# A change to a kernel

A Trainium2 kernel in raw Bass. Each change is traced through the code before it is run; then its result is given, and at the end why.

## The inputs

From the reference program:

~~~python
D_MODEL = 1024
BATCH = 1
SEQ = 512
DEPTH = 1
CHUNK = 64
QBLK = 128
N_MIXERS = 4
N_MEM = 256
ATT_HEADS = 16
ATT_HD = D_MODEL // ATT_HEADS
ML_HEADS = 4
ML_DK = D_MODEL // 2 // ML_HEADS
ML_DV = D_MODEL // ML_HEADS
GLA_HEADS = 4
GLA_DK = D_MODEL // 2 // GLA_HEADS
GLA_DV = D_MODEL // GLA_HEADS
GLA_RANK = 16
GLA_TAU = 16.0
XA_HEADS = 4
XA_HD = D_MODEL // XA_HEADS
D_FF = 2816
CONV_W = 3
DN_ALPHA = (2.0 * DEPTH) ** 0.25
DN_BETA = (8.0 * DEPTH) ** -0.25
LN_EPS = 1e-5
RMS_EPS = 1e-6
FOX_F_BIAS = 2.0
ML_F_BIAS = 3.0
SB_IN = 3 * D_MODEL
FOX_IN = 3 * D_MODEL + ATT_HEADS
ML_WIDTHS = [ML_HEADS * ML_DK, ML_HEADS * ML_DK, ML_HEADS * ML_DV, ML_HEADS * ML_DV, ML_HEADS, ML_HEADS]
GLA_WIDTHS = [GLA_HEADS * GLA_DK, GLA_HEADS * GLA_DK, GLA_HEADS * GLA_DV, GLA_HEADS * GLA_DV, GLA_RANK]
F32 = jnp.float32
HEAD_A = 64
N_HEADS_A = 8
C_A = N_HEADS_A * HEAD_A
R_DECAY = 64
R_ICLR = 64
R_VRES = 32
GN_EPS = HEAD_A * 1e-5
C_B = 512
C_C = 512
N_POOL_GROUPS = 4
def setup_inputs(seed=0):
    out = dict(first_inputs(seed))
    for name, value in second_inputs(seed + 1).items():
        if name != "x":
            out[name + "_2"] = value
    return out
def setup_inputs(seed=0):
    import zlib
    import numpy as np
    out = dict(_drawn_inputs(seed))
    spreads = {}
    factors = {'ffn_conv_b': 4.148,
     'rwkv_w_up_2': 28.766,
     'rwkv_a0_2': 4.333,
     'rwkv_k_k_2': 13.595,
     'rwkv_gn_b_2': 7.606,
     'rwkv_k_a_2': 2.693}
    for name, (base, spread) in spreads.items():
        noise = np.random.default_rng([zlib.crc32(name.encode()), seed]).standard_normal(out[name].shape)
        drawn = base * np.exp(spread * noise) if base else spread * noise
        out[name] = __import__('jax').numpy.asarray(drawn.astype(out[name].dtype))
    for name, factor in factors.items():
        out[name] = (out[name] * factor).astype(out[name].dtype)
    return out
~~~

## The kernel

This version passes the check below. Parts that the changes do not touch are left out, as marked.

~~~python
import numpy as np
from contextlib import ExitStack
import concourse.bass as bass
from concourse import mybir
F32 = mybir.dt.float32
F32R = mybir.dt.float32r
ALU = mybir.AluOpType
ACT = mybir.ActivationFunctionType
P = 128
SEQ = 512
MEM = 256
D = 1024
# ... lines 13 to 19 left out
CA = 4
# ... lines 21 to 28 left out
UNIT = 8 * P
SCRATCH = 1024
STAGE_UNITS = [("sb", 38), ("wo", 8), ("mem", 2), ("xq", 8), ("xo", 8), ("up", 44), ("down", 24),
               ("rwkv", 17), ("conv", 16), ("pool", 8), ("branch", 36), ("out", 8)]
U0, _u = {}, 0
for _name, _n in STAGE_UNITS:
    U0[_name] = _u
    _u += _n
UNITS = _u
UNITS_OF = dict(STAGE_UNITS)
DOWN_UNITS = 3
RING = 4
AHEAD = 3
# ... lines 42 to 47 left out
UP_TURN = UP_BANKS * AHEAD
# ... lines 49 to 76 left out
QB = KB // 2
# ... lines 78 to 80 left out
def build_block(nc, w, xT, memT, vec, const, small, pool_count, outT):
    ctx = ExitStack()
    with ctx:
# ... lines 84 to 211 left out
        t_hi = [at(f"t_hi{n}", [P, QB, HS], hi, F32R) for n, (hi, lo) in enumerate(T_AT)]
        t_lo = [at(f"t_lo{n}", [P, QB, HS], lo, F32R) for n, (hi, lo) in enumerate(T_AT)]
        t_val = [at(f"t_val{n}", [P, QB, HS], lo) for n, (hi, lo) in enumerate(T_AT)]
# ... lines 215 to 218 left out
        gates = at("gates", [P, 4, SEQ], A0 + 80)
        bt = at("bt", [P, 4, SEQ], 105.5)
        outs = at("outs", [P, 2, KB, SEQ // 2], 48)
        ps = ctx.enter_context(nc.psum_tensor("ps", [P, 8, 512], F32))
# ... lines 223 to 265 left out
        whi_made = sem("whi_made")
        wlo_made = sem("wlo_made")
        unit_done = sem("unit_done")
        evac = sem("evac")
# ... lines 270 to 277 left out
        EV0 = {}
        n_ev = 0
        for name, n in (("sb", 38), ("wo", 0), ("mem", 2), ("xq", 8), ("xo", 0), ("up", 44), ("down", 0),
                        ("rwkv", 17), ("conv", 16), ("pool", 8), ("branch", 24), ("out", 9)):
            EV0[name] = n_ev
            n_ev += n
        CREDIT = 2
# ... lines 285 to 407 left out
        br_taken_s = sem("br_taken")
# ... lines 409 to 414 left out
        t_lo_s = sem("t_lo")
        st_sum_s = sem("st_sum")
        st_hi_s = sem("st_hi")
        st_lo_s = sem("st_lo")
        st_done_s = sem("st_done")
        st_copy_s = sem("st_copy")
        st_out_s = sem("st_out")
# ... lines 422 to 427 left out
        def _(sp):
# ... lines 429 to 439 left out
            with sp.Fori(1, U0["xo"] // RING + 1) as i:
                for j in range(RING):
                    sp.wait_ge(unit_done, RING * i + (j - RING + CREDIT + 1))
                    sp.dma_start(stage[:, j, :], w[RING * i + j]).then_inc(landed[j], 16)
            for j in range(RING):
                u, extra = U0["xo"] + RING + j, U0["up"] + j
                sp.wait_ge(unit_done, u - RING + CREDIT + 1)
# ... lines 447 to 449 left out
            for u in range(U0["up"] + RING, U0["up"] + 2 * RING):
                sp.wait_ge(unit_done, u - 2 * RING + CREDIT + 1)
                sp.dma_start(stage[:, u % RING, :], w[u]).then_inc(landed[u % RING], 16)
            with sp.Fori(U0["up"] // RING + 2, U0["rwkv"] // RING) as i:
                for j in range(RING):
                    sp.wait_ge(unit_done, RING * i + (j - RING + CREDIT + 1))
                    sp.dma_start(stage[:, j, :], w[RING * i + j]).then_inc(landed[j], 16)
            for u in range(U0["rwkv"], U0["rwkv"] + 2 * RING):
                if u in EXTRA:
                    sp.wait_ge(unit_done, U0["rwkv"] + CREDIT)
                    sp.dma_start(unit_stage(u), w[u]).then_inc(extra_in[EXTRA.index(u) % EXTRA_PLACES], 16)
                else:
                    sp.wait_ge(unit_done, u - RING + CREDIT + 1)
                    sp.dma_start(stage[:, u % RING, :], w[u]).then_inc(landed[u % RING], 16)
            with sp.Fori(U0["rwkv"] // RING + 2, UNITS // RING) as i:
                for j in range(RING):
                    sp.wait_ge(unit_done, RING * i + (j - RING + CREDIT + 1))
                    sp.dma_start(stage[:, j, :], w[RING * i + j]).then_inc(landed[j], 16)
            for u in range(UNITS // RING * RING, UNITS):
                sp.wait_ge(unit_done, u - RING + CREDIT + 1)
                sp.dma_start(stage[:, u % RING, :], w[u]).then_inc(landed[u % RING], 16)
            def send(half, first, n):
                sp.dma_start(outT[:, half, first:first + n, :], outs[:, half, first:first + n, :]).then_inc(out_sent, 16)
# ... lines 473 to 478 left out
            sp.wait_ge(evac, EV0["out"] + KB + 1 + CREDIT + 3)
# ... lines 480 to 482 left out
            sp.wait_ge(evac, EV0["out"] + KB + 1 + CREDIT + 5)
# ... lines 484 to 489 left out
        def _(pe):
            pe.sem_inc(unit_done, CREDIT)
            def product(out, u, slot, hi, lo, ready=None, blocks=8, k0=0, last_k=None, done=True, between=None):
                pe.wait_ge(wlo_made, 2 * u + 1)
                for k in range(blocks):
                    if k == 4:
                        pe.wait_ge(wlo_made, 2 * u + 2)
                    if between is not None and k in between:
                        between[k]()
                    if ready is not None:
                        pe.wait_ge(*ready(k))
                    if slot is None:
                        wh, wl = unit_hi(u)[:, k * P:(k + 1) * P], unit_lo(u)[:, k * P:(k + 1) * P]
                    else:
                        wh, wl = w_hi[:, slot, k * P:(k + 1) * P], w_lo[:, slot, k * P:(k + 1) * P]
                    first = k0 + k == 0
                    end = k0 + k == (blocks - 1 if last_k is None else last_k)
                    pe.matmul(out, wl, hi(k), start=first, stop=False)
                    pe.matmul(out, wh, lo(k), start=False, stop=False)
                    mm = pe.matmul(out, wh, hi(k), start=False, stop=end)
                if done:
                    mm.then_inc(unit_done, 1)
            def two_products(u, hi, lo, hi_ready, lo_ready, order=None, ahead=None, turn=0):
# ... lines 513 to 515 left out
                def low(at_n):
# ... lines 517 to 521 left out
                    if k == KB - 1:
                        mm.then_inc(unit_done, 1)
# ... lines 524 to 537 left out
            def x_rows(k):
                return x_hi[:, k, :]
            def x_rows_lo(k):
# ... lines 541 to 551 left out
            def first_x_lo(u, k):
                pe.wait_ge(x_split, [k0 <= k < k1 for k0, k1 in X_PIECES].index(True) + 1)
                mm = pe.matmul(ps[:, 1 - u, :], w_hi[:, u, k * P:(k + 1) * P], x_lo[:, k, :], start=False, stop=(k == KB - 1))
                if k == KB - 1:
                    mm.then_inc(unit_done, 1)
# ... lines 557 to 578 left out
            def mem_product(u, bank, at=MEM, between=None):
                product(ps[:, bank, at:at + MEM], u, u % RING, lambda k: m_hi[:, k, :], lambda k: m_lo[:, k, :], between=between)
# ... lines 581 to 637 left out
            def pair(g):
                u = PAIR_UNIT[g]
                both_scores(g)
                product(ps[:, 0, :], u, u % RING, x_rows, x_rows_lo)
                if g:
                    pe.wait_ge(sb_o, g)
                product(ps[:, 1, :], u + 1, (u + 1) % RING, x_rows, x_rows_lo)
# ... lines 645 to 659 left out
                product(ps[:, 0, :], u + 3, (u + 3) % RING, x_rows, x_rows_lo,
# ... lines 661 to 675 left out
            product(ps[:, 0, :], U0["wo"] - 1, (U0["wo"] - 1) % RING, x_rows, x_rows_lo)
# ... lines 677 to 680 left out
            def tiles(n, hi, lo, hi_ready, lo_ready, order=None, ahead=None, evacuated=True):
                if evacuated:
                    pe.wait_ge(evac, EV0[n] + CREDIT)
# ... lines 684 to 690 left out
            def last_halves(hi, lo):
                u = U0["out"] + KB - 1
                pe.wait_ge(evac, KB - 1 + (EV0["out"] + CREDIT - 1))
                pe.wait_ge(wlo_made, 2 * u + 2)
                for half in range(2):
# ... lines 696 to 704 left out
                    mm.then_inc(unit_done if half else half_tile_s, 1)
                half_sums(1)
                for half in range(2):
                    if half:
                        pe.wait_ge(evac, KB + 1 + (EV0["out"] + CREDIT))
# ... lines 710 to 720 left out
            def tile(n, t, hi, lo, between=None):
                u = U0[n] + t
                if n == "out":
                    pe.wait_ge(evac, t + (EV0[n] + CREDIT - 1))
                elif t != 2:
                    pe.wait_ge(y_made, t + (BEFORE["y_made"][n] + CREDIT - 1))
                product(ps[:, 6 if t == 2 and n != "out" else (u + (n == "wo")) % 2, :], u, u % RING, hi, lo, between=between)
# ... lines 728 to 738 left out
            def xa_scores(h):
                if h >= 1:
                    pe.wait_ge(xa_exp, NS * h)
                pe.wait_ge(evac, EV0["xq"] + CREDIT + 2 * h + 2)
# ... lines 743 to 775 left out
            for h in range(XA_HEADS):
                if h == 0:
                    two_products(U0["xq"], x_rows, x_rows_lo, lambda k: (xhi_made, k + 1 + BEFORE["xhi_made"]["wo"]),
                             lambda k: (x_ready, k + 1 + BEFORE["x_ready"]["wo"]))
                for d in range(2 if h else 0):
                    u = U0["xq"] + 2 * h + d
                    pe.wait_ge(evac, EV0["xq"] + 2 * h + d + CREDIT - 1)
                    product(ps[:, u % 2, :], u, u % RING, x_rows, x_rows_lo)
# ... lines 784 to 793 left out
            def xo_half(t, half, between):
# ... lines 795 to 804 left out
                mm.then_inc(unit_done if half else half_tile_s, 1)
            pe.wait_ge(evac, EV0["xo"] + CREDIT)
# ... lines 807 to 816 left out
            def halves(u0, banks, key, half, order, ahead):
                first_n = {n: order.index((n, k)) for n, k in reversed(order)}
                first_k = {k: order.index((n, k)) for n, k in reversed(order)}
                def low(at_n):
# ... lines 821 to 825 left out
                    if half and k == KB - 1:
                        mm.then_inc(unit_done, 1)
# ... lines 828 to 847 left out
            pe.wait_ge(evac, EV0["up"] + CREDIT)
# ... lines 849 to 854 left out
            for l in range(UP_HALVES, UP_BANKS):
                product(ps[:, l, :], U0["up"] + l, (U0["up"] + l) % RING, x_rows, x_rows_lo)
            def up_product(t, i=0):
                pe.wait_ge(ff_conv, UP_TURN * i + (t + 1))
                product(ps[:, t % UP_BANKS, :], UP_TURN * i + (U0["up"] + t), (U0["up"] + t) % RING, x_rows, x_rows_lo)
# ... lines 860 to 864 left out
            def down_tile(t, u, bank, first=False, between=None):
                for c in range(DOWN_UNITS):
                    product(ps[:, bank, :], u + c, (u + c) % RING,
                            lambda k: f_hi[:, 8 * c + k, :], lambda k: f_lo[:, 8 * c + k, :],
                            (lambda k: (ff_made, 8 * c + k + 3)) if first else None,
# ... lines 870 to 872 left out
            down_tile(0, U0["down"], 0, first=True)
            pe.wait_ge(ff_conv, UP_BANKS + 2 * FFB)
            pe.wait_ge(evac, EV0["down"] + CREDIT)
# ... lines 876 to 896 left out
            def down_half(half):
                for c in range(DOWN_UNITS):
# ... lines 899 to 910 left out
                    if half:
                        mm.then_inc(unit_done, 1)
# ... lines 913 to 919 left out
            def shifted(t0, n):
                for t in range(t0, t0 + n):
# ... lines 922 to 925 left out
                    product(ps[:, bank, :], b, None, x_rows, x_rows_lo)
            FIRST = [(0, 0), (0, 1), (0, 2), (1, 0), (1, 1), (1, 2)] + [(n, k) for k in range(3, KB) for n in range(2)] +                 [(n, k) for n in range(2, 5) for k in range(KB)]
            SECOND = [(n, k) for k in range(4) for n in range(5)] + [(n, k) for n in range(5) for k in range(4, KB)]
            pe.wait_ge(evac, EV0["rwkv"] + CREDIT)
# ... lines 930 to 1159 left out
            def conv_blocks(j, k0, k1):
                u = U0["conv"] + j
                if j >= 4 and k0 == 0:
                    pe.wait_ge(evac, EV0["conv"] + j - 3 + CREDIT)
# ... lines 1164 to 1171 left out
                if k1 == KB:
                    mm.then_inc(unit_done, 1)
# ... lines 1174 to 1205 left out
            def mix(j):
                pe.wait_ge(pl_pooled_s, j + 1)
                if j >= 2:
                    pe.wait_ge(pl_out_s, j - 1)
                pe.matmul(ps[:, 2 + j % 2, :], w_small[:, 1, j * P:(j + 1) * P], pld[:, j % 2, :],
                          start=True, stop=True).then_inc(pl_mm_s, 1)
            pe.wait_ge(gn_v_s, 1)
            for j in range(CA):
                for c in range(2):
                    b = U0["pool"] + 2 * j + c
                    pe.wait_ge(evac, EV0["pool"] + 2 * j + c + CREDIT - 1)
                    product(ps[:, b % 2, :], b, b % RING, x_rows, x_rows_lo)
                if j:
                    mix(j - 1)
            def seventh(out, wh, wl, hi, lo, start=False):
                for k in range(QB):
                    cols = slice(k * P, (k + 1) * P)
                    pe.matmul(out, wl[:, cols], hi(k), start=start and k == 0, stop=False, skip_group_check=True)
                    pe.matmul(out, wh[:, cols], lo(k), start=False, stop=False, skip_group_check=True)
                    mm = pe.matmul(out, wh[:, cols], hi(k), start=False, stop=(k == QB - 1), skip_group_check=True)
                return mm
            def x_quarter(r, c):
                return lambda k: x_hi[:, QB * r + k, HALF[c]], lambda k: x_lo[:, QB * r + k, HALF[c]]
            def t_quarter(n):
                return lambda k: t_hi[n][:, k, :], lambda k: t_lo[n][:, k, :]
            def gate_pair(p, b, i=0, first=False):
                left, right = (slice(0, UNIT // 2), slice(UNIT // 2, UNIT))
                hi0, lo0, hi1, lo1 = (t[:, (b + d) % RING, :] for d in range(2) for t in (w_hi, w_lo))
# ... lines 1234 to 1249 stand in the diff
                pe.wait_ge(wlo_made, 24 * i + (2 * b + 3))
                seventh(A, hi0[:, right], lo0[:, right], *x_quarter(1, 0), start=True).then_inc(unit_done, 1)
                pe.wait_ge(st_lo_s, 12 * i + (3 * p + 2))
                pe.wait_ge(st_copy_s, 12 * i + (3 * p + 1))
                n = s_place(1, p)
                seventh(B, s_hi[n], s_lo[n], *t_quarter(1)).then_inc(st_done_s, 1)
                pe.wait_ge(st_lo_s, 12 * i + (3 * p + 3))
                pe.wait_ge(st_copy_s, 12 * i + (3 * p + 2))
                n = s_place(2, p)
                seventh(Cq, s_hi[n], s_lo[n], *x_quarter(1, 1)).then_inc(st_done_s, 1)
# ... lines 1260 to 1267 stand in the diff
                pe.wait_ge(wlo_made, 24 * i + 2 * (b + 3))
                slot = (b + 2) % RING
                for d in range(2):
                    for k in range(4):
                        kk = 4 * d + k
                        wh, wl = w_hi[:, slot, kk * P:(kk + 1) * P], w_lo[:, slot, kk * P:(kk + 1) * P]
                        hi, lo = ys_hi[:, CA * n + k, :], ys_lo[:, CA * n + k, :]
                        o = ps[:, 4 + 2 * (m % 2) + d, :]
                        pe.matmul(o, wl, hi, start=(k == 0), stop=False)
                        pe.matmul(o, wh, lo, start=False, stop=False)
                        mm = pe.matmul(o, wh, hi, start=False, stop=(k == 3))
# ... lines 1279 to 1285 stand in the diff
                for m in range(4):
                    step(i, m, U0["branch"] + 3 * m, i)
            tiles("out", lambda k: mg_hi[:, k, :], lambda k: mg_lo[:, k, :], lambda k: (mg_hi_made_s, k + 1),
                  lambda k: (mg_ready_s, k + 1))
        @block.scalar
        def _(act):
            act.preload_act_table_set("natural_log_exp_and_others")
            act.sem_inc(evac, CREDIT)
            def split_hi(b, i=0, step=0, parts=range(2)):
                if b in EXTRA:
                    act.wait_ge(extra_in[EXTRA.index(b) % EXTRA_PLACES], 16 * (EXTRA.index(b) // EXTRA_PLACES + 1))
                else:
                    beside = len([u for u in EXTRA if u < b and u % RING == b % RING])
                    act.wait_ge(landed[b % RING], 16 * (step // RING) * i + 16 * (b // RING + 1 - beside))
                for part in parts:
                    cols = slice(part * UNIT // 2, (part + 1) * UNIT // 2)
                    act.activation(unit_hi(b)[:, cols], unit_stage(b)[:, cols], ACT.Copy).then_inc(whi_made, 1)
            def take(dst, bank, n, width=SEQ, scale=1.0):
                act.wait_ge(unit_done, n)
# ... lines 1305 to 1322 left out
            def take_mem(u, bank, at=MEM):
                act.wait_ge(unit_done, u + CREDIT + 1)
                dst = mem_k[:, K_UNITS.index(u), :] if u in K_UNITS else mem_vT[:, V_UNITS.index(u) % 2, :]
                act.activation(dst, ps[:, bank, at:at + MEM], ACT.Copy).then_inc(evac, 1)
            def pair(g):
# ... lines 1328 to 1348 left out
                if not last:
                    act.wait_ge(unit_done, u + CREDIT + 2)
# ... lines 1351 to 1383 left out
            def tiles(n):
                for k in range(KB):
                    square_of(n, k, k % 2)
                    if k < KB - 1:
                        split_hi(U0[n] + k + AHEAD)
                    if n == "wo" and k == KB - 2:
                        split_hi(U0["xq"])
            def statistics(n, both=True):
# ... lines 1392 to 1398 left out
                if both:
                    split_hi(U0["xq"] + 1 if n == "wo" else U0[n] + UNITS_OF[n] - 1 + AHEAD)
# ... lines 1401 to 1431 left out
            for h in range(XA_HEADS):
# ... lines 1433 to 1437 left out
                if h == 0:
                    split_hi(U0["xq"] + AHEAD)
# ... lines 1440 to 1463 left out
            for n in range(7):
                xo_square(n)
                if n < 5:
                    split_hi(U0["xo"] + n + AHEAD)
# ... lines 1468 to 1485 left out
            def ff_taken(t, i=0):
                p = UP_TURN // 2 * i + t // 2
                act.wait_ge(ff_made, p + 1)
                act.wait_ge(unit_done, UP_TURN * i + (U0["up"] + t + CREDIT + 1))
# ... lines 1490 to 1523 left out
            for k in range(KB - 1):
                for c in range(DOWN_UNITS):
                    if c == DOWN_UNITS - 1:
                        down_square(k, slice(0, SEQ), k)
                    split_hi(U0["down"] + DOWN_UNITS * k + c + AHEAD)
# ... lines 1529 to 1579 left out
            def scaled(t):
                b = U0["rwkv"] + t
                dst = rw_rk[:, t - 1, :] if 1 <= t <= 8 else rw_vz[:, t - 9, :] if t else lora[:]
                act.wait_ge(unit_done, b + CREDIT + 1)
# ... lines 1584 to 1593 left out
            for part, (dst, bias) in enumerate(((rw_ld, "w0"), (rw_a, "a0"))):
                if part:
                    split_hi(U0["rwkv"] + 6)
                for j in range(CA):
                    act.wait_ge(rw_lora_mm_s, 4 * part + j + 1)
                    act.activation(dst[:, j, :], ps[:, 4 + j, :], ACT.Sigmoid, bias=V(bias, j)).then_inc(rw_sig_s, 1)
# ... lines 1600 to 1729 left out
            def conv_taken(j):
                t, c = j // 4, j % 4
                act.wait_ge(unit_done, U0["conv"] + j + CREDIT + 1)
# ... lines 1733 to 1767 left out
                    act.dma_start(pool_n[:], pool_count).then_inc(pooln_in_s, 16)
                if j == 13:
                    for n in range(4):
                        act.wait_ge(t_made_s, n + 1)
                        act.activation(t_hi[n][:], t_val[n][:], ACT.Copy).then_inc(t_hi_s, 1)
                if c == 3:
                    conv_hi(t - 1)
            conv_hi(CA - 1)
            act.wait_ge(cv_lo_s, CA)
            def pool_hi(j):
                act.wait_ge(pl_out_s, j + 1)
                act.wait_ge(gn_lo_s, 1)
                act.activation(ys_hi[:, 2 * CA + j, :], cb[:, j % 2, 2, :], ACT.Copy).then_inc(pl_hi_s, 1)
            for j in range(CA):
                if j >= 2:
# ... lines 1783 to 1790 stand in the diff
                        act.wait_ge(unit_done, b + CREDIT + 1)
                        act.activation(sg[:, j % 2, :], ps[:, b % 2, :], ACT.Silu).then_inc(evac, 1)
                if j:
                    pool_hi(j - 1)
            def pair_hi(u, part):
                slot, cols = u % RING, slice(part * UNIT // 2, (part + 1) * UNIT // 2)
                act.wait_ge(landed[slot], 16 * (u // RING + 1 - len([v for v in EXTRA if v % RING == slot])))
                act.activation(w_hi[:, slot, cols], stage[:, slot, cols], ACT.Copy).then_inc(whi_made, 1)
            def sum_hi(n, p):
                act.wait_ge(st_sum_s, 4 * p + (1, 3, 4)[n])
                at_n = s_place(n, p)
                act.activation(s_hi[at_n][:], s_val[at_n][:], ACT.Copy).then_inc(st_hi_s, 1)
            def third_hi(u, p):
                act.wait_ge(st_sum_s, 4 * p + 2)
                pair_hi(u, 0)
            def gate(m, p, d):
# ... lines 1807 to 1815 stand in the diff
                split_hi(b + 2)
# ... lines 1817 to 1831 stand in the diff
                gate(m, p, 0)
                sum_hi(0, p + 1)
                sum_hi(1, p + 1)
                pair_hi(b + 3, 1)
# ... lines 1836 to 1852 stand in the diff
            for m in range(4):
                step(m, 2 * QB + m)
                for k in range(2 * m - 2, 2 * m):
                    if k >= 0:
                        merged_hi(k)
            for k in range(KB - 2, KB):
                merged_hi(k)
            act.preload_act_table_set("natural_log_exp_and_others")
            split_hi(U0["out"] + 2)
            for j in range(KB - 1):
                b = U0["out"] + j
                act.wait_ge(unit_done, b + CREDIT + 1)
                act.wait_ge(acc2_made, j + BEFORE["acc2_made"]["out"])
                act.activation(sqv[:, j % 2, :], ps[:, b % 2, :], ACT.Square).then_inc(sq_made, 1)
                act.activation(Y[:, j, :], ps[:, b % 2, :], ACT.Identity, scale=V("post", j)).then_inc(evac, 1)
                if b + AHEAD < UNITS:
                    split_hi(b + AHEAD)
            last = U0["out"] + KB - 1
            act.wait_ge(acc2_made, KB - 1 + BEFORE["acc2_made"]["out"])
            for half in range(2):
                if half:
                    act.wait_ge(unit_done, last + CREDIT + 1)
# ... lines 1875 to 1887 left out
            act.wait_ge(evac, EV0["out"] + KB + 1 + CREDIT + 6)
            act.dma_start(outT[:, 1, 2:3, :], outs[:, 1, 2:3, :]).then_inc(out_sent, 16)
        @block.gpsimd
        def _(pool):
            def split_lo(b, i=0, step=0, parts=range(2)):
                for part in parts:
                    cols = slice(part * UNIT // 2, (part + 1) * UNIT // 2)
                    pool.wait_ge(whi_made, 2 * step * i + (2 * b + part + 1))
                    pool.tensor_tensor(unit_lo(b)[:, cols], unit_stage(b)[:, cols], unit_hi(b)[:, cols].bitcast(F32),
                                       ALU.subtract).then_inc(wlo_made, 1)
            def splits(first, n):
                with pool.Fori(0, n // RING) as i:
                    for j in range(RING):
                        split_lo(first + j, i, RING)
                for u in range(first + n // RING * RING, first + n):
                    split_lo(u)
            splits(0, UNITS_OF["sb"] + AHEAD)
# ... lines 1905 to 1910 left out
            splits(U0["wo"] + AHEAD, KB + 1)
            split_x("wo")
            splits(U0["xq"] + 2, KB + 1)
            splits(U0["xo"] + AHEAD, KB - AHEAD)
            for t in range(UP_HALVES):
                split_lo(U0["up"] + t)
# ... lines 1917 to 1924 left out
            split_lo(U0["up"] + 4)
            pool.sem_inc(ff_made, 2)
# ... lines 1927 to 1930 left out
            def ff_unit(t, i=0):
                if t and t % 2 == 0:
                    ff_low(UP_TURN // 2 * i + t // 2 - 1, (t - 2) % UP_BANKS)
                if t > 1:
                    split_lo(U0["up"] + t + AHEAD, i, UP_TURN)
# ... lines 1936 to 1943 left out
            splits(U0["down"] + AHEAD, DOWN_UNITS * KB - AHEAD + 1)
# ... lines 1945 to 1948 left out
            for k in range(KB):
                x_lo_of(0, k)
                if k in (1, 2):
                    split_lo(U0["rwkv"] + 1, parts=[k - 1])
                if k in (4, 5):
                    split_lo(U0["rwkv"] + 2, parts=[k - 4])
            for t in range(3, 5):
                split_lo(U0["rwkv"] + t)
            for k in range(KB):
                x_lo_of(1, k)
                if k == 4:
                    split_lo(U0["rwkv"] + 5)
            for t in range(6, 12):
                split_lo(U0["rwkv"] + t)
            split_lo(U0["rwkv"] + 12)
            pool.wait_ge(rw_barg_s, CA)
            pool.wait_ge(rw_e_s, 1)
            for j in range(CA):
                if j == 1:
                    split_lo(U0["rwkv"] + 13)
                pool.tensor_tensor(rw_k[:, j, :], rw_k[:, j, :], rw_e[:, j, :], ALU.mult).then_inc(rw_kt_s, 1)
            for t in range(14, 16):
                split_lo(U0["rwkv"] + t)
# ... lines 1972 to 2004 left out
            split_lo(U0["rwkv"] + 16)
# ... lines 2006 to 2009 left out
            for j in range(2):
                split_lo(U0["conv"] + j)
            for c in range(NS):
                for l in range(2, NL + 1):
# ... lines 2014 to 2017 left out
                    if c == 0 and l == 4:
                        split_lo(U0["conv"] + 2)
# ... lines 2020 to 2023 left out
            def conv_lo(t):
                pool.wait_ge(cv_hi_s, t + 1)
                pool.tensor_tensor(ys_lo[:, CA + t, :], cb[:, t % 2, 2, :], ys_hi[:, CA + t, :].bitcast(F32),
                                   ALU.subtract).then_inc(cv_lo_s, 1)
            for j in range(16):
                split_lo(U0["conv"] + AHEAD + j)
                if j >= 6 and j % 4 == 2:
                    conv_lo((j - 6) // 4)
                if j == 8:
                    pool.wait_ge(gn_hi_s, 1)
                    pool.tensor_tensor(ys_lo[:, 0:CA, :], g_sq[:], ys_hi[:, 0:CA, :].bitcast(F32), ALU.subtract).then_inc(gn_lo_s, 1)
                if j == 14:
                    conv_lo(CA - 1)
            def pool_lo(j):
                pool.wait_ge(pl_hi_s, j + 1)
                pool.tensor_tensor(ys_lo[:, 2 * CA + j, :], cb[:, j % 2, 2, :], ys_hi[:, 2 * CA + j, :].bitcast(F32),
# ... lines 2040 to 2047 stand in the diff
                u, part, after = ((0, 0, 3), (1, 1, 1), (0, 1, 4), (1, 0, 2))[n]
                b = U0["branch"] + 3 * p
                slot, cols = (b + u) % RING, slice(part * UNIT // 2, (part + 1) * UNIT // 2)
                pool.wait_ge(whi_made, 2 * b + n + 1)
                pool.wait_ge(st_sum_s, 4 * p + after)
                pool.tensor_tensor(w_lo[:, slot, cols], stage[:, slot, cols], w_hi[:, slot, cols].bitcast(F32),
                                   ALU.subtract).then_inc(wlo_made, 1)
# ... lines 2055 to 2064 stand in the diff
                pool.tensor_tensor(mg_lo[:, k, :], Y[:, k, :], mg_hi[:, k, :].bitcast(F32),
                                   ALU.subtract).then_inc(mg_ready_s, 1)
            for m in range(4):
                split_lo(U0["branch"] + 24 + 3 * m + 2)
                if m < 3:
# ... lines 2070 to 2079 stand in the diff
            for j in range(KB - AHEAD):
                split_lo(U0["out"] + j + AHEAD)
            for half in range(2):
                for n, k in enumerate(POOL_TILES):
                    pool.wait_ge(fin0_s, KB // 2 * half + k // 2 + 1)
                    pool.tensor_tensor(outs[:, half, 3 + n, :], H[:, k, HALF[half]], Y[:, k, HALF[half]], ALU.add).then_inc(fin_p, 1)
        @block.vector
        def _(dve):
            dve.sem_inc(mv_taken, CREDIT)
            chain = [0]
            def link(ins):
                chain[0] += 1
                ins.then_inc(link_s, 1)
                dve.wait_ge(link_s, chain[0])
            dve.memset(zero[:], 0.0).then_inc(zero_made, 1)
            for a, (k0, k1) in enumerate(X_PIECES):
# ... lines 2096 to 2145 left out
            def tiles(n, units=1):
                dve.sem_inc(y_made, CREDIT)
                first = (U0[n] + units + CREDIT)
                for k in range(KB):
                    tile(n, k, k % 2, first + units * k)
                    add(n, k, k % 2)
            def tile(n, k, j, done):
                dve.wait_ge(unit_done, done)
# ... lines 2154 to 2224 left out
            def xa_parts(h):
                two = slice(2 * h, 2 * h + 2)
                if h == 0:
                    dve.wait_ge(evac, EV0["xq"] + CREDIT)
                link(dve.tensor_copy(mk_hi[:, two, :], mem_k[:, two, :]))
                dve.tensor_tensor(mk_lo[:, two, :], mem_k[:, two, :], mk_hi[:, two, :].bitcast(F32), ALU.subtract).then_inc(xa_split, 1)
                for d in range(2):
                    dve.wait_ge(evac, EV0["xq"] + CREDIT + 2 * h + d + 1)
# ... lines 2233 to 2243 left out
            def xo_y(n):
                k, half = XO_PARTS[n]
                cols = xo_cols(n)
                if half is None:
                    dve.wait_ge(unit_done, U0["xo"] + k + 1 + CREDIT)
                    bank = 6 if k == 2 else k % 2
                else:
                    if half:
                        dve.wait_ge(unit_done, U0["xo"] + k + 1 + CREDIT)
# ... lines 2253 to 2297 left out
            dve.sem_inc(y_made, CREDIT)
# ... lines 2299 to 2325 left out
            dve.sem_inc(ff_conv, UP_BANKS)
            dve.sem_inc(ff_f, 2)
            with dve.Fori(0, FFB // 2) as i:
                for j in range(UP_BANKS):
                    p = 2 * i + j // 2
                    tap = lambda c: V("ffn_conv", (2 * c + j % 2) * FFB + p)
                    dve.wait_ge(evac, UP_BANKS * i + (EV0["up"] + j + CREDIT + 1))
# ... lines 2333 to 2352 left out
            dve.sem_inc(y_made, CREDIT)
# ... lines 2354 to 2371 left out
            for k in range(KB - 1):
                dve.wait_ge(unit_done, U0["down"] + DOWN_UNITS * (k + 1) + CREDIT)
# ... lines 2374 to 2431 left out
            dve.wait_ge(unit_done, U0["rwkv"] + CREDIT)
# ... lines 2433 to 2453 left out
            def shift(t):
                dst = rw_rk[:, t - 1, :] if 1 <= t <= 8 else rw_vz[:, t - 9, :] if t else lora[:]
                dve.wait_ge(evac, t + (EV0["rwkv"] + CREDIT + 1))
# ... lines 2457 to 2495 left out
            dve.sem_inc(rw_barg_s, 1)
# ... lines 2497 to 2554 left out
            def conv_out(t):
                B, Cc, Uu = (cb[:, t % 2, n, :] for n in range(3))
                tap = lambda n: V("conv_w", n * CA + t)
                dve.wait_ge(evac, EV0["conv"] + 4 * t + 3 + CREDIT)
# ... lines 2559 to 2565 left out
                dve.wait_ge(evac, EV0["conv"] + 4 * t + 4 + CREDIT)
# ... lines 2567 to 2587 left out
            def whole(n, r, c):
                link(dve.tensor_tensor(t_val[n][:], x_hi[:, QB * r:QB * r + QB, HALF[c]].bitcast(F32),
                                       x_lo[:, QB * r:QB * r + QB, HALF[c]].bitcast(F32), ALU.add))
# ... lines 2591 to 2593 left out
                whole(1, 1, 1)
                dve.tensor_tensor(t_val[0][:], t_val[2][:], t_val[3][:], ALU.subtract).then_inc(t_made_s, 1)
                dve.wait_ge(t_made_s, 1)
                whole(3, 1, 0)
                link(dve.tensor_tensor(t_val[2][:], t_val[1][:], t_val[2][:], ALU.subtract))
                dve.tensor_tensor(t_val[1][:], t_val[1][:], t_val[0][:], ALU.subtract).then_inc(t_made_s, 2)
                dve.wait_ge(t_made_s, 3)
                dve.tensor_tensor(t_val[3][:], t_val[3][:], t_val[1][:], ALU.subtract).then_inc(t_made_s, 1)
            def t_lows():
                for n in range(4):
                    dve.wait_ge(t_hi_s, n + 1)
                    dve.tensor_tensor(t_lo[n][:], t_val[n][:], t_hi[n][:].bitcast(F32), ALU.subtract).then_inc(t_lo_s, 1)
            conv_out(1)
            t_sums()
            conv_out(2)
# ... lines 2609 to 2615 stand in the diff
                dve.wait_ge(evac, EV0["pool"] + 2 * j + 2 + CREDIT)
                dve.scalar_tensor_tensor(out=B[:, 2, :], in0=ps[:, 2 + j % 2, :], scalar=V("pool_scale", j),
                                         in1=sg[:, j % 2, :], op0=ALU.mult, op1=ALU.mult).then_inc(pl_out_s, 1)
            dve.wait_ge(pooln_in_s, 16)
            for j in range(CA):
                src = cb[:, j % 2, 0, :]
                dve.wait_ge(evac, EV0["pool"] + 2 * j + 1 + CREDIT)
                if j >= 2:
                    dve.wait_ge(pl_mm_s, j - 1)
                width, cur, n = 1, src, 0
                while width < POOL_WINDOWS[j]:
                    nxt = pt[:, n % 2, :]
                    link(dve.tensor_copy(nxt[:, 0:width], cur[:, 0:width]))
                    link(dve.tensor_tensor(nxt[:, width:SEQ], cur[:, width:SEQ], cur[:, 0:SEQ - width], ALU.add))
                    cur, width, n = nxt, 2 * width, n + 1
# ... lines 2631 to 2634 left out
            def pair_sums(p):
                u = U0["branch"] + 3 * p
                A11, A12, A21, A22 = (stage[:, (u + d) % RING, h * UNIT // 2:(h + 1) * UNIT // 2] for d in range(2) for h in range(2))
                S1, S2, S4 = (s_val[s_place(n, p)][:] for n in range(3))
                dve.wait_ge(whi_made, 2 * u + 2)
                if p:
                    dve.wait_ge(st_done_s, 4 * (p - 1) + 4)
                dve.tensor_tensor(S1, A21, A22, ALU.add).then_inc(st_sum_s, 1)
                dve.wait_ge(st_sum_s, 4 * p + 1)
                dve.tensor_tensor(A21, A11, A21, ALU.subtract).then_inc(st_sum_s, 1)
                dve.tensor_tensor(S2, S1, A11, ALU.subtract).then_inc(st_sum_s, 1)
                dve.wait_ge(st_sum_s, 4 * p + 3)
                dve.tensor_tensor(S4, A12, S2, ALU.subtract).then_inc(st_sum_s, 1)
            def pair_sum_los(p):
                for n in range(3):
                    at_n = s_place(n, p)
                    dve.wait_ge(st_hi_s, 3 * p + n + 1)
                    dve.tensor_tensor(s_lo[at_n][:], s_val[at_n][:], s_hi[at_n][:].bitcast(F32), ALU.subtract).then_inc(st_lo_s, 1)
            def gate_out(p):
                g = 2 * (p % 2)
                dve.wait_ge(st_done_s, 4 * p + 4)
                dve.wait_ge(st_copy_s, 3 * p + 3)
                g0 = gates[:, g, :].rearrange("p (h n) -> p h n", n=HS)
                dve.tensor_tensor(g0, g0, quarter[:, 1:4:2, :], ALU.add).then_inc(st_out_s, 1)
            def gate_out2(p):
# ... lines 2660 to 2667 stand in the diff
                dve.wait_ge(unit_done, b + 2 + CREDIT + 1)
                if p == 0:
                    dve.wait_ge(pl_lo_s, CA)
                    dve.memset(Y[:], 0.0).then_inc(br_sum_s, 1)
                for d in range(2):
                    g = 2 * (m % 2) + d
                    dve.wait_ge(evac, EV0["branch"] + 2 * p + d + 1 + CREDIT)
                    dve.tensor_tensor(bt[:, g, :], gates[:, g, :], ps[:, 4 + g, :], ALU.mult).then_inc(br_taken_s, 1)
                    dve.wait_ge(br_taken_s, 2 * p + d + 1 + 4)
# ... lines 2677 to 2686 stand in the diff
            dve.memset(acc2[:], 0.0).then_inc(acc2_made, 1)
            with dve.Fori(0, KB // 2 - 1) as i:
                for j in range(2):
                    add_square("out", 2 * i + j, j)
            add_square("out", KB - 2, 0)
            def half_variance(half):
                dve.wait_ge(sums_done, half + 1 + BEFORE["sums_done"]["out"])
                dve.tensor_scalar(rstd[:, HALF[half]], ps[:, SUM_BANK[half], HALF[0]], RMS_EPS, None, ALU.add).then_inc(var_made, 1)
            def last_scale(half, i):
                two = slice(2 * i, 2 * i + 2)
                dve.tensor_tensor(Y[:, two, HALF[half]], Y[:, two, HALF[half]],
                                  ps[:, SUM_BANK[half], HALF[0]].unsqueeze(1).to_broadcast([P, 2, SEQ // 2]), ALU.mult).then_inc(fin0_s, 1)
            half_variance(0)
            for half in range(2):
                dve.wait_ge(evac, EV0["out"] + KB + half + CREDIT)
# ... lines 2702 to 2710 left out
def lay_out(i):
# ... lines 2712 to 2731 left out
    first = np.zeros((UNITS_OF["sb"], P, UNIT), np.float32)
    wkv = in_tiles(f(i["xa_wkv"])[0])
    early = KB - UNITS_OF["mem"]
    first[K_UNITS[:early]], first[V_UNITS] = wkv[:early], wkv[KB:]
    first[[u for u in range(UNITS_OF["sb"]) if u not in K_UNITS + V_UNITS]] = sb
    w = np.concatenate([first, in_tiles(f(i["mix_wo"])[0]), wkv[early:KB], in_tiles(f(i["xa_wq"])[0]),
# ... lines 2738 to 2774 left out
~~~

## The check

Each version is built for the chip and then run in the instruction-level simulator with its race detector on. The run must end, and the outputs must be finite and agree with the reference within bounds. A version can fail by a data race, a semaphore race, a deadlock, NaN or inf, wrong values, a read of memory that it has not written, or a refusal by the build. The simulator fills memory that was never written with NaN and refuses most reads of bytes that still belong to an earlier tile. The race detector takes semaphore waits and drains, with what follows from them, as order. Queue order serves between TensorE's matmuls and transposes, except in the row-tile case below; on another engine it does not order a compute instruction's write after an earlier compute instruction's read, whatever the distance. It also counts as data races, when nothing orders them, two engines on one PSUM bank and 32-partition quadrant, reads included; two matmuls from different row tiles of one tiling mode into one bank and quadrant; and two Pool instructions in which different Q7 cores both read or both write the same 16 partitions, the cores being counted from each operand's start partition. A wait on an engine's compute instruction covers its earlier compute instructions. Most reads of SBUF or PSUM bytes last written under another tensor's name are refused, padding included.

## Change 1, to the kernel above

~~~diff
--- before.py
+++ after.py
@@ -1234,16 +1234,14 @@
                 A, Dq, Cq, B = (quarter[:, n, :] for n in (1, 2, 3, 4))
                 if first:
                     pe.wait_ge(pl_out_s, CA - 1)
+                    pe.wait_ge(t_lo_s, 4)
                 pe.wait_ge(st_out_s, 8 * i + (2 * p + 2))
                 pe.wait_ge(wlo_made, 24 * i + (2 * b + 1))
                 seventh(B, hi0[:, left], lo0[:, left], *x_quarter(0, 0), start=True).then_inc(st_done_s, 1)
                 pe.wait_ge(wlo_made, 24 * i + (2 * b + 2))
                 if first:
-                    pe.wait_ge(t_lo_s, 4)
-                    pe.wait_ge(evac, EV0["branch"] + CREDIT)
+                    pe.wait_ge(evac, EV0["branch"] + 2 + CREDIT)
                 seventh(Dq, hi1[:, right], lo1[:, right], *t_quarter(3), start=True)
-                if first:
-                    mix(CA - 1)
                 pe.wait_ge(st_lo_s, 12 * i + (3 * p + 1))
                 n = s_place(0, p)
                 seventh(Cq, s_hi[n], s_lo[n], *t_quarter(0)).then_inc(st_done_s, 1)
@@ -1260,8 +1258,17 @@
                 pe.wait_ge(wlo_made, 24 * i + (2 * b + 4))
                 pe.wait_ge(st_copy_s, 12 * i + (3 * p + 3))
                 seventh(B, hi1[:, left], lo1[:, left], *t_quarter(2)).then_inc(unit_done, 1)
-            def step(n, m, b, i=0, first=False):
-                gate_pair(m, b, i, first)
+            def gate_units(b):
+                for d in range(2):
+                    pe.wait_ge(evac, EV0["branch"] + d + CREDIT - 1)
+                    product(ps[:, b % 2 if d == 0 else 1 - b % 2, :], b + d, (b + d) % RING, x_rows, x_rows_lo)
+                    if d == 0:
+                        mix(CA - 1)
+            def step(n, m, b, i=0, opening=None):
+                if opening == 0:
+                    gate_units(b)
+                else:
+                    gate_pair(m, b, i, first=opening == 1)
                 st = (b - U0["branch"]) // 3
                 pe.wait_ge(br_taken_s, 8 * i + (2 * st + 1))
                 pe.wait_ge(br_taken_s, 8 * i + (2 * st + 2))
@@ -1279,7 +1286,7 @@
                 mm.then_inc(unit_done, 1)
             pe.wait_ge(gn_lo_s, 1)
             for m in range(4):
-                step(0, m, U0["branch"] + 3 * m, first=m == 0)
+                step(0, m, U0["branch"] + 3 * m, opening=m)
             pe.wait_ge(cv_lo_s, CA)
             pe.wait_ge(pl_lo_s, CA)
             with pe.Fori(1, 3) as i:
@@ -1783,8 +1790,7 @@
                     act.wait_ge(pl_lo_s, j - 1)
                 for c in range(2):
                     b = U0["pool"] + 2 * j + c
-                    if j < CA - 1:
-                        split_hi(b + 2)
+                    split_hi(b + 2)
                     if c == 0:
                         take(cb[:, j % 2, 0, :], b % 2, b + CREDIT + 1)
                     else:
@@ -1807,9 +1813,24 @@
                 act.wait_ge(st_out_s, 2 * p + d + 3)
                 g = gates[:, 2 * (m % 2) + d, :]
                 act.activation(g, g, ACT.Sigmoid).then_inc(evac, 1)
-            def step(m, p, first=False):
+            def first_step():
+                b = U0["branch"]
+                for d in range(2):
+                    act.wait_ge(br_taken_s, d + 1)
+                    act.wait_ge(unit_done, b + d + CREDIT + 1)
+                    act.activation(gates[:, d, :], ps[:, b % 2 if d == 0 else 1 - b % 2, :], ACT.Sigmoid).then_inc(evac, 1)
+                    if d == 0:
+                        split_hi(b + 2)
+                        pool_hi(CA - 1)
+                pair_hi(b + 3, 0)
+                pair_hi(b + 4, 1)
+                sum_hi(0, 1)
+                sum_hi(1, 1)
+                pair_hi(b + 3, 1)
+                sum_hi(2, 1)
+                third_hi(b + 4, 1)
+            def step(m, p):
                 b, g = U0["branch"] + 3 * p, 2 * (m % 2)
-                more = p < 3 * QB - 1
                 act.wait_ge(br_taken_s, 2 * p + 1)
                 act.wait_ge(st_done_s, 4 * p + 1)
                 act.activation(gates[:, g, 0:HS], quarter[:, 4, :], ACT.Copy).then_inc(st_copy_s, 1)
@@ -1817,15 +1838,13 @@
                 act.wait_ge(br_taken_s, 2 * p + 2)
                 act.wait_ge(st_done_s, 4 * p + 2)
                 act.activation(gates[:, g + 1, :], ps[:, 1, :], ACT.Copy).then_inc(st_copy_s, 1)
-                if first:
-                    pool_hi(CA - 1)
                 act.wait_ge(st_done_s, 4 * p + 3)
                 act.activation(gates[:, g, HS:SEQ], quarter[:, 4, :], ACT.Copy).then_inc(st_copy_s, 1)
-                if not more:
+                if p == 3 * QB - 1:
                     split_hi(b + 3)
+                    split_hi(b + 4)
                     gate(m, p, 0)
                     gate(m, p, 1)
-                    split_hi(b + 4)
                     return
                 pair_hi(b + 3, 0)
                 pair_hi(b + 4, 1)
@@ -1836,17 +1855,10 @@
                 gate(m, p, 1)
                 sum_hi(2, p + 1)
                 third_hi(b + 4, p + 1)
-            b = U0["branch"]
-            pair_hi(b, 0)
-            pair_hi(b + 1, 1)
-            sum_hi(0, 0)
-            sum_hi(1, 0)
-            pair_hi(b, 1)
-            sum_hi(2, 0)
-            third_hi(b + 1, 0)
+            first_step()
             act.wait_ge(pl_pooled_s, CA)
-            for p in range(2 * QB):
-                step(p % QB, p, first=p == 0)
+            for p in range(1, 2 * QB):
+                step(p % QB, p)
             def merged_hi(k):
                 act.wait_ge(br_sum_s, k + (2 * KB + 2))
                 act.activation(mg_hi[:, k, :], Y[:, k, :], ACT.Copy).then_inc(mg_hi_made_s, 1)
@@ -2040,8 +2052,7 @@
                                    ALU.subtract).then_inc(pl_lo_s, 1)
             for j in range(CA):
                 for c in range(2):
-                    if 2 * j + c + AHEAD < 2 * CA:
-                        split_lo(U0["pool"] + 2 * j + c + AHEAD)
+                    split_lo(U0["pool"] + 2 * j + c + AHEAD)
                     if j and c == 0:
                         pool_lo(j - 1)
             def pair_lo(p, n):
@@ -2055,10 +2066,10 @@
             def pair_los(p):
                 for n in range(4):
                     pair_lo(p, n)
-            pair_los(0)
-            pool_lo(CA - 1)
             for p in range(2 * QB):
                 split_lo(U0["branch"] + 3 * p + 2)
+                if p == 0:
+                    pool_lo(CA - 1)
                 pair_los(p + 1)
             def merged_lo(k):
                 pool.wait_ge(mg_hi_made_s, k + 1)
@@ -2070,10 +2081,10 @@
                     pair_los(2 * QB + m + 1)
                 else:
                     split_lo(U0["out"])
+                    split_lo(U0["out"] + 1)
                 for k in range(2 * m - 2, 2 * m):
                     if k >= 0:
                         merged_lo(k)
-            split_lo(U0["out"] + 1)
             for k in range(KB - 2, KB):
                 merged_lo(k)
             split_lo(U0["out"] + 2)
@@ -2609,7 +2620,12 @@
             t_lows()
             conv_out(3)
             dve.sem_inc(br_taken_s, 4)
-            dve.sem_inc(st_out_s, 2)
+            dve.sem_inc(st_out_s, 4)
+            dve.sem_inc(st_sum_s, 4)
+            dve.sem_inc(st_hi_s, 3)
+            dve.sem_inc(st_lo_s, 3)
+            dve.sem_inc(st_done_s, 4)
+            dve.sem_inc(st_copy_s, 3)
             def pool_out(j):
                 B = cb[:, j % 2, :, :]
                 dve.wait_ge(pl_mm_s, j + 1)
@@ -2660,8 +2676,6 @@
                 g1 = gates[:, 2 * (p % 2) + 1, :].rearrange("p (h n) -> p h n", n=HS)
                 dve.wait_ge(unit_done, U0["branch"] + 3 * p + 2 + CREDIT)
                 dve.tensor_tensor(g1, g1, quarter[:, 4:5, :].to_broadcast([P, 2, HS]), ALU.add).then_inc(st_out_s, 1)
-            pair_sums(0)
-            pair_sum_los(0)
             pool_out(CA - 1)
             def taken(p):
                 b, m = U0["branch"] + 3 * p, p % QB
@@ -2677,10 +2691,12 @@
                     dve.wait_ge(br_sum_s, 2 * p + d + 1)
                     dve.tensor_tensor(Y[:, 2 * m + d, :], Y[:, 2 * m + d, :], bt[:, g, :], ALU.add).then_inc(br_sum_s, 1)
             for p in range(3 * QB):
-                gate_out(p)
+                if p:
+                    gate_out(p)
                 if p < 3 * QB - 1:
                     pair_sums(p + 1)
-                gate_out2(p)
+                if p:
+                    gate_out2(p)
                 if p < 3 * QB - 1:
                     pair_sum_los(p + 1)
                 taken(p)
~~~

### Trace

1. The hunks in order, without judgement.
 - PE `gate_pair`: the `t_lo_s` wait moves to the top, the `evac` wait becomes `EV0["branch"] + 2 + CREDIT`, and `mix(CA - 1)` leaves. Banks 0 to 2 are touched.
 - PE `gate_units`, new: two plain `product` calls on units b and b+1 into banks 1 and 0, with `mix(CA - 1)` between them (bank 3). `step` takes `opening`.
 - ACT: the pool loop's `split_hi(b + 2)` loses its guard. `first_step` is new, the priming block goes, and the last step's `split_hi(b + 4)` moves earlier.
 - Pool: the pool-stage `split_lo` loses its guard, `pair_los(0)` goes, `pool_lo(CA - 1)` moves after the first `split_lo`, and `split_lo(U0["out"] + 1)` moves.
 - DVE: credits on `st_out_s`, `st_sum_s`, `st_hi_s`, `st_lo_s`, `st_done_s` and `st_copy_s`. Pair 0's sums and `gate_out` calls go.

2. Constants. Summing `STAGE_UNITS`: conv 149, pool 165, branch 173, out 209, UNITS 217. `EV0["pool"]` = 125, `EV0["branch"]` = 133, `EV0["out"]` = 157. RING 4, AHEAD 3, CREDIT 2.

3. Banks of `gate_units`: b = 173, so d=0 uses bank 1 and d=1 uses bank 0. Unit 171 used bank 1 and unit 172 bank 0. The d=0 wait is evac 133+0+1 = 134, which is 132 real evacuations, so unit 171 has been taken. The d=1 wait is 135, real 133, so unit 172 has been taken. `mix(3)` writes bank 3 after `pe.wait_ge(pl_out_s, j - 1)` = 2, which covers pool_out(1), the previous reader of bank 3. These are ordered.

4. Does a plain product on 173 and 174 give the same value as the seven-product form? `A11..A22` are unit d, half h, paired with `x_quarter(r, c)` over k = 4r to 4r+3. Unit d is thus output tile d over eight k blocks, which is what `product` computes. The values agree.

5. Bank reuse by pair 1. B is quarter 4 (bank 2) and follows `pl_out_s` 3, so pool_out(2) has read bank 2. Dq and A follow evac 137, real 135, which is both sigmoids of `first_step`. `pe.wait_ge(evac, EV0["branch"] + 2 + CREDIT)` closes this.

6. Credits. Could DVE's `sem_inc(st_done_s, 4)` mix with PE's increments? PE's first `st_done_s` increment comes after `t_lo_s` and `pl_out_s` 3, and that pool_out(2) increment comes after the credits on DVE. ACT's `st_hi_s` increments follow `st_sum_s` >= 5, and `st_copy_s` follows `st_done_s` >= 5, both beyond the credits. No semaphore race shows there.

7. Possible cycle at the start: ACT `pool_hi(3)` needs `pl_out_s` 4, pool_out(3) needs `pl_mm_s` 4 and evac 125+6+2+2 = 135, and `mix(3)` follows product 173. Product 173 needs `wlo_made` 348. ACT's pool loop now gives `split_hi` 167 to 174, so 173 and 174 have their high parts. Unit 175's high part comes in `first_step` after unit 173's evacuation. Nothing waits in a circle here.

8. Pool's low-part sequence, counted. The conv loop does `split_lo(U0["conv"] + AHEAD + j)` for j = 0..15: units 152 to 167, so `wlo_made` stands at 336. The pool loop now does `split_lo(U0["pool"] + 2 * j + c + AHEAD)` without a guard: first trip 168, middle trip 2j+c=5 gives 173 (348), 2j+c=6 gives 174 (350), last trip 2j+c=7 gives 165+7+3 = 175 (352).

9. The next loop begins at p=0 with `split_lo(U0["branch"] + 3 * p + 2)` = 173+2 = 175. Is unit 175 split twice? Before the change, the guard `2 * j + c + AHEAD < 2 * CA` stopped at unit 172, `pair_los(0)` supplied the four halves of 173 and 174, and p=0 supplied 175. The new loop covers all three, and the p=0 line still stands. Unit 175 is split twice, taking `wlo_made` to 354 before any half of unit 176.

10. ACT does not match this: `split_hi(b + 2)` in `first_step` makes 175 once, so `whi_made` stays at 352. The second `split_lo(175)` waits only for `whi_made` 351 and 352, which are already met.

11. Consequence at step 0. PE in `step` waits `wlo_made` at `2 * (b + 3)` = 352, then its matmuls read `w_lo[:, slot]` with slot 175 % 4 = 3. The first split alone satisfies 352. The second split writes the same `w_lo` slot 3 with no wait on PE, and PE has no wait on that second write. Write and read are unordered on two engines. The Trainium skill states that the engines run in parallel and synchronize only through semaphores, so nothing else orders them.

12. Consequence at pair 1, b = 176, slot 0. PE waits `wlo_made` 2*176+1 = 353 and reads `lo0[:, left]`, which is `w_lo` slot 0. The duplicate already supplies 353 and 354. `pair_lo(1, 0)`, which writes that half, becomes increment 355. So PE may read slot 0 before `pair_lo(1, 0)` has written it, unordered with Pool's write. The other waits, `pl_out_s` 3, `t_lo_s` 4 and `st_out_s` 4 (the new credit), do not depend on `pair_lo(1, 0)`.

13. Does something later restore the count? `split_lo(U0["out"] + 1)` is moved, not added, and `pair_los(p + 1)` is unchanged for p >= 0. The surplus of two lasts through the out stage, so every later threshold is met one unit's two halves too early.

14. A further access by the duplicate: it reads stage slot 3. SP refills that slot with unit 179 once `unit_done` reaches 179-4+3 = 178, meaning unit 175 is done on PE. PE's wait of 352 does not cover the duplicate read, so this too lacks order.

15. Ranking. The rewrite of `w_lo` slot 3 against step 0's matmuls comes first and does not depend on timing; early reads at pair 1 follow and could also give wrong values. Extra increments release waits and do not block, so a deadlock is not indicated. The forecast is a data race in `w_lo`, caused by unit 175 being split twice on Pool.

Verdict before the run: it fails with a data race (chance of passing: 3 in 100).

### Result

The version failed with a data race.

~~~text
RaceCondition: Single-core race (core 0)
READ(stage_50) without proper synchronization with prior op WRITE(w_lo_49) which is Pool instruction #514, but this READ is only synchronized with Pool instructions through #510.
Prior Instruction I-12187 :  PL TensorTensor wait:S[whi_made]>=351 out=[dt.float32r@w_lo_49_set+3072:[[4096, 128], [1, 512]]] in=[dt.float32@stage_50_set+3072:[[4096, 128], [1, 512]], dt.float32@w_hi_51_set+3072:[[4096, 128], [1, 512]]] op=AluOpType.subtract  update:S[wlo_made]++1
Current Instruction I-12191 :  PL TensorTensor wait:S[whi_made]>=351 out=[dt.float32r@w_lo_49_set+3072:[[4096, 128], [1, 512]]] in=[dt.float32@stage_50_set+3072:[[4096, 128], [1, 512]], dt.float32@w_hi_51_set+3072:[[4096, 128], [1, 512]]] op=AluOpType.subtract  update:S[wlo_made]++1
~~~

## Trying a fix

Step 9 found this. Both Pool instructions, I-12187 and I-12191, wait `whi_made` >= 351 and write `w_lo` at +3072, slot 3's first half: unit 175 twice. The order, covered only through #510, misses #514. The p = 0 `split_lo` must go, since the unguarded pool loop already supplies 175.

~~~diff
--- before.py
+++ after.py
@@ -2068,7 +2068,8 @@
                     pair_lo(p, n)
             for p in range(2 * QB):
-                split_lo(U0["branch"] + 3 * p + 2)
                 if p == 0:
                     pool_lo(CA - 1)
+                else:
+                    split_lo(U0["branch"] + 3 * p + 2)
                 pair_los(p + 1)
             def merged_lo(k):
~~~

Unit 175 is split once, so `wlo_made` stands at 352 before `pair_lo(1, 0)` makes it 353, matching `whi_made` and PE's thresholds through unit 210. `pool_lo(CA - 1)` keeps its place. The main remaining risk is `first_step` writing `gates` before ACT's `pl_pooled_s` wait, which formerly preceded every such write; the left-out addresses decide whether that matters. The counts and credits otherwise fit, so a pass is likely. Chance of passing: 80 in 100.

The patched version passed the check.

The run confirms that one split of unit 175 clears the race; the patched version was not run on a chip. The patch cures the fault and gives up nothing but the duplicate. In the cause, "The p = 0 `split_lo` must go" is too strong: ending the pool loop's splits at unit 174 would do as well. The pass reports no race on `gates`, the forecast's main risk, whose addresses are left out.

## Why change 1 failed

The rule that decides the case comes from the check: semaphore waits and drains, with what follows from them, count as order. The second split of a unit waits on nothing that the first raises, so its place behind the first in Pool's queue does not help.

In the printed pair the second split reads, as `stage_50`, what the first wrote as `w_lo_49`. The surplus in `wlo_made` could harm a chip by the code's arithmetic: PE's wait for 353 is met before `pair_lo(1, 0)` writes slot 0. The Trainium skill's overview of the architecture says engines are ordered only by semaphores. That reading on a chip is not run.

Before the change, the guard `2 * j + c + AHEAD < 2 * CA` ended the earlier splits at unit 172.

The trace in hindsight. The forecast of a data race was right. Step 9 decided it: "Unit 175 is split twice".

Step 15 is false where "The rewrite of `w_lo` slot 3 against step 0's matmuls comes first": the reported pair is Pool against Pool, the two splits themselves. No step tested that pair.

The runs settle the double split. They do not show the PE hazards of steps 11 and 12, the early counts of step 13 or the missing order between the stage read of step 14 and SP's refill. These follow from the code, but no run reported them. The patched version lacks them, because the second split is gone.

To carry over. When a guard is removed from a prefetch loop, list the last units it now covers and check that the following loop does not make one of them again. Here the repeat wrote the slot without a wait on the first write and also raised the counting semaphore ahead of its thresholds.
